# A change to a kernel

A Trainium2 kernel in Tile for eight cores. Each change is traced through the code before it is run; then its result is given, and at the end why.

## The inputs

From the reference program:

~~~python
D_MODEL = 1024
BATCH = 1
SEQ = 256
DEPTH = 2
GRID_W = 64
CTX_LEN = 256
N_EVEN = (DEPTH + 1) // 2
N_ODD = DEPTH // 2
HEAD_DIM = 64
ATTN_HEADS = 8
KV_HEADS = 2
GQA_GROUP = ATTN_HEADS // KV_HEADS
WINDOW = 128
ATTN_BLOCK = 128
ROPE_BASE = 10000.0
GMLP_GROUPS = 8
GMLP_DIM = 64
CHUNK = 128
Q_W = ATTN_HEADS * HEAD_DIM
KV_W = KV_HEADS * HEAD_DIM
A_W = GMLP_GROUPS * GMLP_DIM
IN_W = Q_W + 2 * KV_W + 2 * A_W
MIX_W = Q_W + A_W
POOL_WINDOWS = (2, 4, 8, 16)
POOL_GROUPS = 4
POOL_DIM = D_MODEL // POOL_GROUPS
PEER_HEADS = 8
PEER_NKEYS = 128
PEER_EXPERTS = PEER_NKEYS * PEER_NKEYS
PEER_TOPK = 16
PEER_DKEY = 256
PEER_DHALF = PEER_DKEY // 2
PEER_BLOCK = 128
N_MOD = 6
EPS = 1e-6
kernel_name = 'hybrid_swa_gmlp_pool_peer_dit'
_drawn_inputs = setup_float32
def setup_float32(seed: int = 0) -> dict:
    key = jax.random.key(0)
    ks = jax.random.split(key, 20)
    D = D_MODEL
    def nrm(k, shape, s):
        return jax.random.normal(k, shape, jnp.float32) * s
    return {
        'x': nrm(ks[0], (BATCH, SEQ, D), 1.0),
        'c': nrm(ks[1], (BATCH, D), 1.0),
        'ctx': nrm(ks[2], (BATCH, CTX_LEN, D), 1.0),
        'c_ctx': nrm(ks[3], (D,), 1.0),
        'mod_w': nrm(ks[4], (DEPTH, D, N_MOD * D), 0.5 * D ** -0.5),
        'mod_b': nrm(ks[5], (DEPTH, N_MOD * D), 0.02),
        'norm1_g': 1.0 + nrm(ks[6], (DEPTH, D), 0.02),
        'norm2_g': 1.0 + nrm(ks[7], (DEPTH, D), 0.02),
        'attn_in_w': nrm(ks[8], (N_EVEN, D, IN_W), D ** -0.5),
        'attn_out_w': nrm(ks[9], (N_EVEN, MIX_W, D), MIX_W ** -0.5),
        'attn_sink': nrm(ks[10], (N_EVEN, ATTN_HEADS), 0.5),
        'gmlp_w_s': nrm(ks[11], (N_EVEN, GMLP_GROUPS, CHUNK, CHUNK), CHUNK ** -0.5),
        'gmlp_b_s': 1.0 + nrm(ks[12], (N_EVEN, GMLP_GROUPS, CHUNK), 0.02),
        'pool_w': nrm(ks[13], (N_ODD, POOL_GROUPS, POOL_DIM, POOL_DIM), POOL_DIM ** -0.5),
        'pool_scale': 1.0 + nrm(ks[14], (N_ODD, D), 0.02),
        'peer_w_q': nrm(ks[15], (DEPTH, D, PEER_HEADS * PEER_DKEY), D ** -0.5),
        'peer_sub_keys': nrm(ks[16], (DEPTH, 2, PEER_NKEYS, PEER_DHALF), PEER_DHALF ** -0.5),
        'peer_down': nrm(ks[17], (DEPTH, PEER_EXPERTS, D), D ** -0.5),
        'peer_up': nrm(ks[18], (DEPTH, PEER_EXPERTS, D), 0.5),
        'final_g': 1.0 + nrm(ks[19], (D,), 0.02),
    }
def setup_float32(seed=0):
    import zlib
    import numpy as np
    out = dict(_drawn_inputs(seed))
    spreads = {}
    factors = {'ctx': 2.681,
     'norm1_g': 4.399,
     'norm2_g': 23.234,
     'attn_sink': 8.0,
     'gmlp_b_s': 18.407,
     'pool_scale': 24.411,
     'final_g': 7.947}
    for name, (base, spread) in spreads.items():
        noise = np.random.default_rng([zlib.crc32(name.encode()), seed]).standard_normal(out[name].shape)
        drawn = base * np.exp(spread * noise) if base else spread * noise
        out[name] = __import__('jax').numpy.asarray(drawn.astype(out[name].dtype))
    for name, factor in factors.items():
        out[name] = (out[name] * factor).astype(out[name].dtype)
    return out
def setup_inputs():
    return {k: jnp.asarray(v).astype(jnp.bfloat16) for k, v in setup_float32(0).items()}
~~~

## The kernel

This version passes the check below. Parts that the changes do not touch are left out, as marked.

~~~python
import numpy as np
import concourse.bass as bass
from concourse import mybir
BF = mybir.dt.bfloat16
F32 = mybir.dt.float32
U16 = mybir.dt.uint16
ACTF = mybir.ActivationFunctionType
ALU = mybir.AluOpType
AX = mybir.AxisListType
ENG = mybir.EngineType
GROUPS = [list(range(8))]
EPS = 1e-6
NEG = -3.0e38
C8 = ("core_a", "core_b", "hbm")
def input_shard_spec():
    return {
        "mod_w": (None, None, C8),
        "mod_b": (None, C8),
        "attn_sink": (None, C8),
        "gmlp_w_s": (None, C8, None, None),
        "gmlp_b_s": (None, C8, None),
        "peer_w_q": (None, None, C8),
        "peer_down": (None, C8, None),
        "peer_up": (None, C8, None),
    }
def _tables():
# ... lines 27 to 43 left out
    for m in range(128):
        if m % 32 < 16:
            b[m + 16, 512 + m] = -1.0
        else:
            b[m - 16, 512 + m] = 1.0
    sel = np.zeros((8, 128, 2, 32), np.float32)
# ... lines 50 to 60 left out
def kernel(tc, ins, outs):
    import ml_dtypes
    nc = tc.nc
    V, S, P, T = nc.vector, nc.scalar, nc.gpsimd, nc.tensor
# ... lines 65 to 71 left out
    NOSYNC = mybir.DependencyInfo(mybir.DependencyClass.NoSync, mybir.DependencyReason.DATA)
    SYNC = mybir.DependencyInfo(mybir.DependencyClass.Sync, mybir.DependencyReason.DATA)
    def load(out, in_, after=None, eng=None):
        d = (eng or nc.sync).dma_start(out=out, in_=in_)
        if after is not None:
            tc.add_manual_dep(d.ins, after.ins.name, SYNC, reason="pace")
        return d
    def pe():
        return tc.manual_schedule(engines={ENG.PE})
    def exchange(dst, src, repeat=None, rearrange=None):
        with tc.collective(replica_groups=GROUPS, shared_outs=[dst], sems=1) as cc:
            (recv,) = cc.sems
            inc = cc.remote_dma_broadcast_einops(dst, src, remote_sem=recv, repeat=repeat, rearrange=rearrange)
            cc.wait_inc(recv, inc, acquire=[dst])
    def gather(dst, src):
        exchange(dst, src, repeat="R p f -> S p R f")
    def a2a(dst, src):
        exchange(dst, src, rearrange="R P S F -> S P R F")
    def exp_tables(after=None):
        i = S.preload_act_table_set("natural_log_exp_and_others")
        if after is not None:
            tc.add_manual_dep(i.ins, after.ins.name, NOSYNC, reason="table order")
        return i
    def follow(i, after):
        tc.add_manual_dep(i.ins, after.ins.name, NOSYNC, reason="order")
        return i
    def order(*engines):
        return tc.manual_schedule(engines=set(engines))
    with tc.sbuf_pool(name="main", bufs=1) as mp, \
# ... lines 101 to 103 left out
        def ps(shape, dt=F32):
            return pp.tile(shape, dt, name="ps", tag="ps")
        wps = pp.tile([128, 512], F32, name="wps", tag="wps", bufs=1)
        wsrc = mp.tile([128, 512], BF, name="wsrc")
        V.memset(wsrc[:], 0.0)
        def warm(n, after=None):
            with pe():
                for k in range(n):
                    i = T.matmul(wps[:], lhsT=wsrc[:, 0:128], rhs=wsrc[:], start=True, stop=True)
                    if k == 0 and after is not None:
                        follow(i, after)
        def mt(shape, dt, name):
            return mp.tile(shape, dt, name=name)
# ... lines 117 to 149 left out
        def bc(ap2, n):
            return ap2.unsqueeze(2).to_broadcast([128, ap2.shape[1], n])
        def bd(ap2, k):
            return ap2.unsqueeze(1).to_broadcast([128, k, ap2.shape[1]])
        def mod_matmul(wt, p=None, js=range(6)):
            p = p or ps([128, 6, 4])
            with pe():
                for j in js:
                    for k in range(8):
                        T.matmul(p[:, j, :], lhsT=wt[:, k, j * 128:(j + 1) * 128], rhs=sc4[:, k, :], start=k == 0, stop=k == 7)
            return p
        def mod_finish(l, p):
            t = rp.tile([128, 6, 2], F32, name="mtmp", bufs=2)
            mb = bc(vec[:, 64 + 6 * l:70 + 6 * l], 2)
            V.tensor_tensor(t[:], p[:, :, 2:4], mb, ALU.add)
            return V.tensor_tensor(msend[l][:], p[:, :, 0:2], t[:], ALU.add)
        def mod_gather(l):
            gather(mall[l][:].rearrange("p (r j) c -> p r (j c)", r=8), msend[l][:].rearrange("p j c -> p (j c)"))
# ... lines 168 to 170 left out
        def et(shape, dt, name):
            return ep.tile(shape, dt, name=name, tag=tags.get(name, name))
# ... lines 173 to 176 left out
        cn_ = et([128, 2, 1024], BF, "cnat")
        def load_vec(t, r0, n, dst, eng=nc.sync, after=None):
            src = t[:, :].rearrange("a (b f) -> (a b) f", f=128) if len(t.shape) == 2 else t[:].rearrange("(b f) -> b f", f=128)
            load(dst[r0:r0 + n, :], src, eng=eng, after=after)
        load(xn_[:], ins["x"][0].rearrange("(a p) d -> p a d", p=128))
        load_vec(ins["c"], 0, 8, cvec_n)
        load_vec(ins["c_ctx"], 8, 8, cvec_n)
        load(idt[:], b_d[:, 0:128], eng=nc.scalar)
        load(mw[:, :, 0:384], msrc[:, :, 0:384])
        load_vec(ins["mod_b"], 64, 12, vec_n, nc.scalar)
# ... lines 187 to 193 left out
        def load_win(k, after=None):
            c0, base = wslices[k]
            load(win[:, :, c0:c0 + 64], w_src[:, :, bass.ds(base, 64)], after=after)
        for k in (4, 3):
            load_win(k)
        def modv(l, c, col=0):
            return mall[l][:, 8 * c:8 * c + 8, col]
        def a_of(l, c, g, col, name):
            a = mt([128, 8], F32, name)
            i = V.scalar_tensor_tensor(a[:], modv(l, c, col), 1.0, g, ALU.add, ALU.mult)
            return a, i
# ... lines 205 to 208 left out
        def load_down(l, c, after):
            t = stp.tile([128, 2, 1024], BF, name="nat", tag="nat")
            load(t[:], dn_src[l][:, 2 * c:2 * c + 2, :], after=after)
            stages[l].append(t)
        def load_up(l, c, after):
            load(up[:, 2 * c:2 * c + 2, :], up_src[l][:, 2 * c:2 * c + 2, :], after=after)
        def trans_pe(l, b):
            p = ps([128, 8, 128], BF)
            for d in range(8):
                T.transpose(p[:, d, :], stages[l][b // 2][:, b % 2, d * 128:(d + 1) * 128], ident)
            return p
        def evac(b, p, eng):
            if eng is S:
                S.copy(downT[:, b], p[:])
            else:
                V.tensor_copy(downT[:, b], p[:])
        def trans(l, b, eng):
            evac(b, trans_pe(l, b), eng)
        manual = order(ENG.PE, ENG.DVE, ENG.Activation)
        manual.__enter__()
        warm(8)
        xT = et([128, 8, 256], BF, "xT")
        for hf in range(2):
# ... lines 232 to 235 left out
            if hf:
                S.copy(xT[:, 4:8, :], p[:])
            else:
                V.tensor_copy(xT[:, 0:4, :], p[:])
        p = ps([128, 16], BF)
        T.transpose(p[:], cvec_n[:, :], idt[0:16, 0:16])
        V.tensor_copy(cvec[:], p[:])
        th = rp.tile([128, 16], F32, name="th")
# ... lines 244 to 249 left out
        sl = rp.tile([128, 16], F32, name="sl")
# ... lines 251 to 312 left out
        shc = modv(0, 0, 1)
        def hc_of(dt, eng):
            src = pct[dt // 4][:, dt % 4, :]
            if eng is S:
                S.activation(hc[:, dt, :], src, ACTF.Identity, bias=shc[:, dt:dt + 1], scale=A1c[:, dt:dt + 1])
            else:
                V.tensor_scalar(hc[:, dt, :], src, A1c[:, dt:dt + 1], shc[:, dt:dt + 1], ALU.mult, ALU.add)
        kw = dict(skip_group_check=True)
        def proj(dt):
            f, e = dt == 0, dt == 4
            for n, hx in enumerate((hh, hl)):
                s0, s1 = f and n == 0, e and n == 1
                T.matmul(b1[:], lhsT=win[:, dt, 192:320], rhs=hx[:, dt, :], start=s0, stop=s1, **kw)
                for a in range(2):
                    T.matmul(b2[:, a * 128:(a + 1) * 128], lhsT=hx[:, dt, a * 128:(a + 1) * 128], rhs=win[:, dt, 128:256], start=s0 and a == 0, stop=s1, **kw)
        def proj_qk(dt):
            T.matmul(b0[:], lhsT=win[:, dt, 0:128], rhs=hh[:, dt, :], start=dt == 0, stop=dt == 4, **kw)
# ... lines 330 to 337 left out
        def hf_of(dt):
            hfd[dt] = rp.tile([128, 256], F32, name="hf")[:]
            V.scalar_tensor_tensor(hfd[dt], xT[:, dt, :], A1[:, dt:dt + 1], rx[:], ALU.mult, ALU.mult)
        def hh_of(dt):
            S.activation(hh[:, dt, :], hfd[dt], ACTF.Identity, bias=sh[:, dt:dt + 1])
        def hl_of(dt):
            V.scalar_tensor_tensor(hl[:, dt, :], hfd[dt], sh[:, dt:dt + 1], hh[:, dt, :], ALU.add, ALU.subtract)
# ... lines 345 to 354 left out
        for hf_ in range(2):
            p = ps([128, 4, 256], BF)
            for d in range(4):
                for a in range(2):
                    T.transpose(p[:, d, a * 128:(a + 1) * 128], cnn[:, a, (hf_ * 4 + d) * 128:(hf_ * 4 + d + 1) * 128], ident)
            pct.append(p)
        hl_of(1)
        proj(1)
# ... lines 363 to 439 left out
        for a in range(2):
            st = rp.tile([128, V.BN_STATS_DIM], F32, name="bnst")
            V.bn_stats(st[:], vf[:, a, :])
            sts.append(st)
        for a in range(2):
            V.bn_aggr(ag[:, a, :], sts[a][:])
# ... lines 446 to 455 left out
        def row_max(a):
            V.reduce_max(zz[:, a:a + 1], sco[a][:], axis=AX.X)
            V.tensor_scalar(zz[:, 2 + a:3 + a], zz[:, a:a + 1], -0.125, sinkf[:, 1:2], ALU.mult, ALU.min)
            S.activation(pr[:, a, :], sco[a][:], ACTF.Exp, bias=zz[:, 2 + a:3 + a], scale=0.125, accum_out=zz[:, 4 + a:5 + a])
            S.activation(zz[:, 6 + a:7 + a], sinkf[:, 0:1], ACTF.Exp, bias=zz[:, 2 + a:3 + a])
# ... lines 461 to 482 left out
        for a in range(2):
# ... lines 484 to 487 left out
            if a:
                V.tensor_copy(pT[:, :, a * 128:(a + 1) * 128], p[:])
            else:
                S.copy(pT[:, :, a * 128:(a + 1) * 128], p[:])
        S.copy(csend[64:128, :, 0, :], catv)
        V.tensor_tensor(csend[64:128, :, 1, :], catv, csend[64:128, :, 0, :], ALU.subtract)
        po = ps([64, 256])
        for a in range(2):
            for kt in range(4):
                T.matmul(po[:, a * 128:(a + 1) * 128], lhsT=vall[:, kt, :], rhs=pT[:, kt, a * 128:(a + 1) * 128], start=kt == 0, stop=kt == 3)
        pov = po[:].rearrange("p (s t) -> p s t", s=8)
        S.copy(csend[0:64, :, 0, :], pov)
        pmark = V.tensor_tensor(csend[0:64, :, 1, :], pov, csend[0:64, :, 0, :], ALU.subtract)
        trans(0, 0, S)
        a2a(crecv[:], csend[:].rearrange("p s h t -> p s (h t)"))
        V.tensor_copy(xo[0][:], xT[:, :, bass.ds(pid * 32, 32)])
        V.tensor_copy(vec[:, 32:64], pvec[:, 32:64])
        A2 = [None, None]
        A2[0], a2mark = a_of(0, 4, vec[:, 32:40], 0, "A2_0")
        trans(0, 1, V)
        load(wq[:], wq_src[0], after=pmark)
        for c in range(3, 6):
            load_down(0, c, pmark)
        warm(4)
        py = [ps([128, 4, 64]) for _ in range(2)]
        for dt in range(8):
            for r in range(8):
                T.matmul(py[dt // 4][:, dt % 4, :], lhsT=wout[:, r, dt * 128:(dt + 1) * 128], rhs=crecv[:, r, :], start=r == 0, stop=r == 7)
        early_t = []
        def residual(xin, xout, py, g, fill):
            t2 = [rp.tile([128, 4, 32], F32, name="res%d" % k, bufs=1) for k in range(2)]
            sq = [rp.tile([128, 4, 32], BF, name="sq%d" % k, bufs=1) for k in range(2)]
            def mult(k):
                src = py[k][:]
                if src.shape[2] == 64:
                    V.tensor_reduce(t2[k][:], src.rearrange("p d (h t) -> p d t h", h=2), AX.X, ALU.add)
                    src = t2[k][:]
                V.tensor_tensor(t2[k][:], src, bc(g[:, 4 * k:4 * k + 4], 32), ALU.mult)
            def add(k):
                V.tensor_tensor(xout[:, 4 * k:4 * k + 4], t2[k][:], xin[:, 4 * k:4 * k + 4], ALU.add)
            def square(k):
                V.tensor_tensor(sq[k][:], xout[:, 4 * k:4 * k + 4], xout[:, 4 * k:4 * k + 4], ALU.mult)
            if py[0].shape[2] == 64:
                steps = ((mult, 0), (add, 0), (square, 0), (mult, 1), (add, 1), (square, 1))
            else:
                steps = ((mult, 0), (mult, 1), (add, 0), (add, 1), (square, 0), (square, 1))
            fill()
            for f, k in steps:
                f(k)
            return sq
        sqs = residual(xo[0], xo[1], py, modv(0, 2), lambda: early_t.extend((trans_pe(0, 2), trans_pe(0, 3))))
        manual.__exit__(None, None, None)
        early.__exit__(None, None, None)
        late = tc.sbuf_pool(name="late", bufs=1)
        lp = late.__enter__()
        manual = order(ENG.PE, ENG.DVE, ENG.Activation)
        manual.__enter__()
        ltags = {}
        def lt(shape, dt, name, **kw):
            return lp.tile(shape, dt, name=name, tag=ltags.get(name, name), **kw)
        mw1 = lt([128, 8, 768], BF, "mw1")
        w1p = lt([128, 4, 2, 256], BF, "poolw")
        marks = {}
        def norm_mod(x, A, sh, hi, fill=lambda: None):
            xa = rp.tile([128, 8, 32], F32, name="xa", bufs=2)
            h = rp.tile([128, 8, 32], F32, name="hmod", bufs=2)
            p = ps([128, 32])
            for dt in range(8):
                T.matmul(p[:], lhsT=ones[:], rhs=sqs[dt // 4][:, dt % 4, :], start=dt == 0, stop=dt == 7)
            va = rp.tile([128, 32], F32, name="va32", bufs=1)
            S.activation(va[:], p[:], ACTF.Ln, bias=epst[:], scale=1.0 / 1024)
            r = rp.tile([128, 32], F32, name="rstd32", bufs=2)
            S.activation(r[:], va[:], ACTF.Exp, scale=-0.5)
            V.tensor_tensor(xa[:], x[:], bc(A, 32), ALU.mult)
            fill()
            for k in (slice(0, 4), slice(4, 8)):
                V.tensor_tensor(xa[:, k], xa[:, k], bd(r[:], 4), ALU.mult)
                V.tensor_tensor(hi[k.start // 4][:], xa[:, k], bc(sh[:, k], 32), ALU.add)
            V.tensor_tensor(h[:], xa[:], bc(sh, 32), ALU.add)
            return h
        def peer(l, xin, xout, fill1, fill2, late_trans, closing, loads):
            h = norm_mod(xin, A2[l][:], modv(l, 3), hsh, fill1)
            V.tensor_tensor(hsl[:, 0:4], h[:, 0:4], hsh[0][:], ALU.subtract)
            loads["q"](V.tensor_tensor(hsl[:, 4:8], h[:, 4:8], hsh[1][:], ALU.subtract))
            dsts = [hrh[k][:].rearrange("p r d t -> p r (d t)") for k in range(2)] + [hrl[:].rearrange("p r d t -> p r (d t)")]
            with tc.collective(replica_groups=GROUPS, shared_outs=dsts, sems=3) as cc:
                for sem, dst, src in zip(cc.sems, dsts, (hsh[0], hsh[1], hsl)):
                    cc.remote_dma_broadcast_einops(dst, src[:].rearrange("p d t -> p (d t)"), remote_sem=sem, repeat="R p f -> S p R f")
                for sem, dst in zip(cc.sems, dsts):
                    cc.wait_inc(sem, 16, acquire=[dst])
            fill2()
            pq = [ps([128, 8, 32]) for _ in range(2)]
            qh = lp.tile([128, 2, 256], BF, name="qh", bufs=1)
            ql = lp.tile([128, 2, 256], BF, name="ql", bufs=1)
            for n in range(3):
                for hf in range(2):
                    for dt in (range(4), range(4, 8), range(8))[n]:
                        T.matmul(pq[hf][:], lhsT=wq[:, dt, hf * 128:(hf + 1) * 128], rhs=hrl[:, :, dt, :] if n == 2 else hrh[n][:, :, dt % 4, :],
                                 start=dt == 0 and n == 0, stop=dt == 7 and n == 2)
            for hf in range(2):
                pqv = pq[hf][:].rearrange("p r t -> p (r t)")
                S.copy(qh[:, hf, :], pqv)
                V.tensor_tensor(ql[:, hf, :], pqv, qh[:, hf, :], ALU.subtract)
            actv = lt([128, 16, 256], BF, "actv")
            pas = {}
            def act_block(i2, us=(0, 1)):
                pa = pas.setdefault(i2, None)
                if pa is None:
                    pa = pas[i2] = ps([128, 2, 8, 32])
                for u in us:
                    for dt in range(8):
                        T.matmul(pa[:, u], lhsT=downT[:, 2 * i2 + u, dt, :], rhs=hrh[dt // 4][:, :, dt % 4, :], start=dt == 0, stop=dt == 7)
                if us[-1] == 0:
                    return
                S.activation(actv[:, 2 * i2:2 * i2 + 2, :], pa[:].rearrange("p u r t -> p u (r t)"), ACTF.Gelu_apprx_tanh)
            act_block(0, (0,))
            psx = [ps([128, 2, 128]) for _ in range(2)]
            for hf in range(2):
                for tt in range(2):
                    for n, qq in enumerate((qh, ql)):
                        T.matmul(psx[hf][:, tt, :], lhsT=qq[:, hf, tt * 128:(tt + 1) * 128], rhs=keysT[l][:, hf, :], start=n == 0, stop=n == 1)
            v16 = lp.tile([128, 2, 2, 16], F32, name="v16", bufs=1)
            ix = lp.tile([128, 2, 2, 16], U16, name="ix", bufs=1)
            ixf = lp.tile([128, 2, 2, 17], BF, name="ixf", bufs=1)
            cand = lp.tile([128, 2, 17, 8], F32, name="cand", bufs=1)
            bv = lp.tile([128, 2, 16], F32, name="bv", bufs=1)
            pos = lp.tile([128, 2, 16], U16, name="pos", bufs=1)
            pab = lp.tile([128, 3, 2, 16], U16, name="pab", bufs=1)
            kab = lp.tile([128, 2, 2, 16], BF, name="kab", bufs=1)
            ge = lp.tile([128, 2, 16], F32, name="ge", bufs=1)
            zs = lp.tile([128, 3, 2], F32, name="zs", bufs=1)
            ds = lp.tile([128, 2, 3, 16], BF, name="ds", bufs=1)
            act_block(0, (1,))
            act_block(1)
            act_block(2)
            def top16(items):
                works = [rp.tile([128, it[2].shape[1]], F32, name="work%d" % it[2].shape[1], bufs=2) for it in items]
                for v, i, s_ in items:
                    V.max(v[:, 0:8], s_)
                for v, i, s_ in items:
                    V.max_index(i[:, 0:8], v[:, 0:8], s_)
                for (v, i, s_), w_ in zip(items, works):
                    V.match_replace(w_[:], v[:, 0:8], s_, NEG)
                for (v, i, s_), w_ in zip(items, works):
                    V.max(v[:, 8:16], w_[:])
                for (v, i, s_), w_ in zip(items, works):
                    V.max_index(i[:, 8:16], v[:, 8:16], w_[:])
            for hf in range(2):
                top16([(v16[:, tt, hf], ix[:, tt, hf], psx[hf][:, tt, :]) for tt in range(2)])
            V.tensor_tensor(cand[:, :, 0:2, :].rearrange("p t r c -> p t (r c)"), v16[:, :, 0, 0:1].to_broadcast([128, 2, 16]), v16[:, :, 1, :], ALU.add)
            V.tensor_tensor(cand[:, :, 2:17, :], v16[:, :, 0, 1:16].unsqueeze(3).to_broadcast([128, 2, 15, 8]),
                            v16[:, :, 1, 0:8].unsqueeze(2).to_broadcast([128, 2, 15, 8]), ALU.add)
            V.tensor_copy(ixf[:, :, :, 1:17], ix[:])
            top16([(bv[:, tt], pos[:, tt], cand[:, tt].rearrange("p a b -> p (a b)")) for tt in range(2)])
            V.tensor_tensor(ge[:], bv[:], bv[:, :, 0:1].to_broadcast([128, 2, 16]), ALU.subtract)
            S.activation(ge[:], ge[:], ACTF.Exp)
            act_block(3)
            late_trans()
            pm1 = mod_matmul(mw1) if l == 0 else None
            act_block(4)
            act_block(5, (0,))
            V.tensor_scalar(pab[:, 0], pos[:], 3, None, ALU.logical_shift_right)
            V.tensor_scalar(pab[:, 1], pos[:], 7, None, ALU.bitwise_and)
            V.tensor_copy(ixf[:, :, 0, 0:1], ix[:, :, 0, 0:1])
            V.tensor_copy(kab[:, 0], pab[:, 0])
            V.tensor_scalar(pab[:, 2], pab[:, 0], 1, 8, ALU.is_equal, ALU.mult)
            eqs = [lp.tile([128, 17 - hf, 2, 16], BF, name="eq%d" % hf, bufs=1) for hf in range(2)]
            def eq_(hf):
                n = 17 - hf
                V.tensor_tensor(eqs[hf][:].rearrange("p a t k -> p a (t k)"), iok[:, 0:n, :], bd(kab[:, hf].rearrange("p t k -> p (t k)"), n), ALU.is_equal)
            def pick(hf):
                n = 17 - hf
                eq = eqs[hf]
                V.tensor_tensor(eq[:], eq[:], ixf[:, :, hf, hf:17].rearrange("p t a -> p a t").unsqueeze(3).to_broadcast([128, n, 2, 16]), ALU.mult)
            def total(hf):
                with nc.allow_low_precision("indices below 128 are exact in bf16"):
                    V.tensor_reduce(ds[:, :, hf, :], eqs[hf][:].rearrange("p a t k -> p t k a"), AX.X, ALU.add)
            eq_(0)
            V.tensor_tensor(kab[:, 1], pab[:, 1], pab[:, 2], ALU.add)
            eq_(1)
            pick(0)
            pick(1)
            V.reduce_sum(zs[:, 0, :], ge[:], axis=AX.X)
            total(0)
            V.reciprocal(zs[:, 1, :], zs[:, 0, :])
            V.tensor_tensor(ds[:, :, 2, :], ge[:], bc(zs[:, 1, :], 16), ALU.mult)
            total(1)
            dr = lp.tile([128, 8, 2, 3, 16], BF, name="dr")
            gather(dr[:].rearrange("p r a x k -> p r (a x k)"), ds[:].rearrange("p a x k -> p (a x k)"))
            if l == 0:
                mod_finish(1, pm1)
                mod_gather(1)
            dx = lp.tile([128, 2, 3, 8, 16], BF, name="dx")
            dxm = V.tensor_copy(dx[:].rearrange("p a x r k -> p (a x) r k"), dr[:].rearrange("p r a x k -> p (a x) r k"))
            loads["dx"](dxm)
            pi = ps([128, 3, 32])
            for x in range(3):
                for tt in range(2):
                    T.matmul(pi[:, x, :], lhsT=dx[:, tt, x].rearrange("p r k -> p (r k)"), rhs=sel[:, tt, :], start=tt == 0, stop=tt == 1)
            fr = lp.tile([128, 3, 32], BF, name="fr", bufs=1)
            V.tensor_copy(fr[:], pi[:])
            act_block(5, (1,))
            grs, precvs = {}, {}
            ohs = {}
            def onehot(c, parts=((0, 1),), steps=range(3)):
                if c not in ohs:
                    ohs[c] = [lp.tile([128, 2, 128, 4], BF, name="o%d" % n, bufs=2) for n in (1, 2)]
                o1, o2 = ohs[c]
                for hs in parts:
                    h = slice(hs[0], hs[-1] + 1)
                    def f(x):
                        v = fr[:, x, 8 * c + 4 * hs[0]:8 * c + 4 * hs[-1] + 4]
                        return v.rearrange("p (h t) -> p h t", t=4).unsqueeze(2).to_broadcast([128, len(hs), 128, 4])
                    io = iot[:].unsqueeze(1).to_broadcast([128, len(hs), 128, 4])
                    for n in steps:
                        if n == 0:
                            V.tensor_tensor(o1[:, h], io, f(0), ALU.is_equal)
                        elif n == 1:
                            V.tensor_tensor(o2[:, h], io, f(1), ALU.is_equal)
                        else:
                            V.tensor_tensor(o1[:, h], o1[:, h], f(2), ALU.mult)
            gss = {}
            def build(c, halves=range(2)):
                o1, o2 = ohs[c]
                gs = gss.get(c)
                if gs is None:
                    gs = gss[c] = lp.tile([128, 128, 8], BF, name="gs", bufs=2)
                for h in halves:
                    pg = ps([128, 4, 128])
                    for u in range(4):
                        T.matmul(pg[:, u, :], lhsT=o2[:, h, :, u], rhs=o1[:, h, :, u], start=True, stop=True)
                    gm = S.copy(gs[:, :, 4 * h:4 * h + 4], pg[:].rearrange("p u i -> p i u"))
                if halves[-1] == 0:
                    return
                loads["g"](c, gm)
                dst, sem = grs[c][:].rearrange("p r i t -> p r (i t)"), cc.sems[c]
                inc = cc.remote_dma_broadcast_einops(dst, gs[:].rearrange("p (s i) t -> p s (i t)", s=8), remote_sem=sem, rearrange="R P S F -> S P R F")
                cc.wait_inc(sem, inc, acquire=[dst])
            ws, pus = {}, {}
            def weight(c, k):
                w_ = lp.tile([128, 16, 8, 8], BF, name="W", bufs=2)
                av = actv[:].rearrange("p i (r t) -> p i r t", r=8)[:, :, :, 8 * c:8 * c + 8]
                gv = grs[c][:].rearrange("p r i t -> p i r t")
                for e in (slice(0, 14), slice(14, 16)) if k == 0 else (slice(0, 16),):
                    wi = V.tensor_tensor(w_[:, e], av[:, e], gv[:, e], ALU.mult)
                loads["w%d" % k](wi)
                ws[c] = w_
            def upmm(c, d0, d1, blocks=range(16)):
                if d0 == 0 and blocks[0] == 0:
                    pus[c] = [ps([128, 4, 64]) for _ in range(2)]
                for dt in range(d0, d1):
                    for i in blocks:
                        T.matmul(pus[c][dt // 4][:, dt % 4, :], lhsT=up[:, i, dt * 128:(dt + 1) * 128], rhs=ws[c][:, i].rearrange("p r t -> p (r t)"),
                                 start=i == 0 and dt % 4 == 0, stop=i == 15, skip_group_check=True)
                if d1 == 8:
                    psend = lp.tile([128, 8, 8, 8], BF, name="psend", bufs=2)
                    for h in range(2):
                        marks[c] = S.copy(psend[:, :, 4 * h:4 * h + 4], pus[c][h][:].rearrange("p d (s t) -> p s d t", s=8))
                    precv = lp.tile([128, 8, 64], BF, name="precv", bufs=4)
                    a2a(precv[:], psend[:].rearrange("p s d t -> p s (d t)"))
                    precvs[c] = precv
            def finish(c):
                pz = ps([128, 8, 8])
                for r in range(8):
                    T.matmul(pz[:].rearrange("p d t -> p (d t)"), lhsT=ident, rhs=precvs[c][:, r, :], start=r == 0, stop=r == 7)
                t = rp.tile([128, 8, 8], F32, name="pres", bufs=2)
                V.tensor_tensor(t[:], pz[:], bc(modv(l, 5), 8), ALU.mult)
                t8 = slice(8 * c, 8 * c + 8)
                return V.tensor_tensor(xout[:, :, t8], t[:], xin[:, :, t8], ALU.add)
            c0, c1, c2, c3 = (0, 3, 1, 2) if l == 0 else (0, 1, 2, 3)
            onehot(c0, ((0,), (1,)))
            act_block(6, (0,))
            for c in range(4):
                grs[c] = lp.tile([128, 8, 16, 8], BF, name="gr", bufs=4)
            block = tc.collective(replica_groups=GROUPS, shared_outs=[grs[c][:].rearrange("p r i t -> p r (i t)") for c in range(4)], sems=4)
            cc = block.__enter__()
            build(c0, (0,))
            build(c0, (1,))
            act_block(6, (1,))
            onehot(c1)
            act_block(7)
            build(c1)
            onehot(c2, steps=(0, 1))
            weight(c0, 0)
            onehot(c2, steps=(2,))
            upmm(c0, 0, 2, range(14))
            upmm(c0, 0, 2, range(14, 16))
            upmm(c0, 2, 4)
            build(c2)
            onehot(c3)
            weight(c1, 1)
            upmm(c0, 4, 6)
            build(c3)
            block.__exit__(None, None, None)
            upmm(c0, 6, 8)
            exp_tables()
            upmm(c1, 0, 4)
            weight(c2, 2)
            upmm(c1, 4, 8)
            weight(c3, 3)
            upmm(c2, 0, 2)
            loads["f0"](finish(c0))
            upmm(c2, 2, 5)
            closing(finish, upmm)
        nop = lambda i: None
        def fill1_0():
            evac(2, early_t[0], S)
            evac(3, early_t[1], S)
            for b in (4, 5):
                trans(0, b, S)
        def fill2_0():
            for l in range(2):
                p = ps([128, 2, 128], BF)
                for h in range(2):
                    T.transpose(p[:, h, :], keys[:, l, h, :], ident)
                V.tensor_copy(keysT[l][:], p[:])
            for b in range(6, 12):
                trans(0, b, S if b in (8, 11) else V)
        def q_loads0(i):
            for c in range(6, 8):
                load_down(0, c, i)
            load(mw1[:], ins["mod_w"][1].rearrange("(k p) n -> p k n", p=128), after=i)
            for c in range(5):
                load_up(0, c, i)
        def dx_loads0(i):
            for c in range(5, 8):
                load_up(0, c, i)
        def g_loads0(c, i):
            if c == 0:
                load(wq[:], wq_src[1], after=i)
            elif c == 3:
                load(w1p[:], ins["pool_w"][0].rearrange("g (c p) e -> p g c e", p=128), after=i)
        def w0_loads0(i):
            load_down(1, 0, i)
        def w1_loads0(i):
            load_down(1, 1, i)
        def late0():
            for b in range(12, 16):
                trans(0, b, S)
        A1l = mt([128, 8], F32, "A1_1")
        G1 = lt([128, 8], F32, "G1")
        hedge = lt([128, 8, 2, 8], BF, "hedge")
        hrecv = lt([128, 10, 8, 2, 8], BF, "hrecv")
        hw = lt([128, 8, 48], F32, "hw")
        s2 = lt([128, 8, 47], F32, "s2")
        s4 = lt([128, 6, 45], F32, "s4")
        s8 = lt([128, 4, 41], F32, "s8")
        s16 = lt([128, 2, 33], F32, "s16")
        plh = lt([128, 8, 32], BF, "plh")
        nh1 = lt([128, 8, 32], BF, "nh1")
        h1 = hw[:, :, 8:40]
        P.memset(hrecv[:, 0], 0.0)
        P.memset(hrecv[:, 9], 0.0)
        def vectors1():
            V.scalar_tensor_tensor(A1l[:], modv(1, 1), 1.0, vec[:, 24:32], ALU.add, ALU.mult)
            A2[1], _ = a_of(1, 4, vec[:, 40:48], 0, "A2_1")
            V.tensor_tensor(G1[:], modv(1, 2), vec[:, 48:56], ALU.mult)
        def groups(t, c, step, n):
            return t.rearrange("p d (e t) -> p d e t", t=8)[:, :, c:c + (n - 1) * step + 1:step, :]
        def norm1(c, step, n):
            x = groups(xo[2][:], c, step, n)
            b4 = lambda a: a.unsqueeze(2).unsqueeze(3).to_broadcast([128, 8, n, 8])
            sq = rp.tile([128, 8, n, 8], BF, name="sqn%d" % n, bufs=1)
            hf = rp.tile([128, 8, n, 8], F32, name="hfn%d" % n, bufs=1)
            V.tensor_tensor(sq[:], x, x, ALU.mult)
            V.tensor_tensor(hf[:], x, b4(A1l[:]), ALU.mult)
            va = rp.tile([128, n, 8], F32, name="van%d" % n, bufs=1)
            def second():
                p = ps([128, n, 8])
                for dt in range(8):
                    T.matmul(p[:], lhsT=ones[:], rhs=sq[:, dt], start=dt == 0, stop=dt == 7)
                S.activation(va[:], p[:], ACTF.Ln, bias=epst[:], scale=1.0 / 1024)
                S.activation(va[:], va[:], ACTF.Exp, scale=-0.5)
                V.tensor_tensor(hf[:], hf[:], va[:].unsqueeze(1).to_broadcast([128, 8, n, 8]), ALU.mult)
                V.tensor_tensor(groups(h1, c, step, n), hf[:], b4(modv(1, 0)), ALU.add)
                for k in range(n):
                    V.scalar_tensor_tensor(groups(nh1[:], c + k * step, 1, 1)[:, :, 0], hf[:, :, k], -1.0, bc(modv(1, 0), 8), ALU.mult, ALU.subtract)
            return second
        def sums(lvl, a, b):
            src, dst, o, n = ((hw, s2, 0, 1), (s2, s4, 2, 2), (s4, s8, 2, 4), (s8, s16, 2, 8))[lvl]
            V.tensor_tensor(dst[:, :, a:b], src[:, o:, a:b], src[:, o:, a + n:b + n], ALU.add)
        def mean(g, a, b):
            sw = (s2, s4, s8, s16)[g]
            o = (7, 6, 4, 0)[g]
            V.tensor_tensor(plh[:, 2 * g:2 * g + 2, a:b], sw[:, 0:2, a + o:b + o], bd(cnt[:, g, a:b], 2), ALU.mult)
        def closing0(finish, upmm):
            vectors1()
            m = finish(3)
            load_down(1, 3, m)
            edges = norm1(0, 3, 2)
            upmm(1, 5, 8)
            edges()
            V.tensor_copy(hedge[:], groups(h1, 0, 3, 2))
            gather(hrecv[:, 1:9].rearrange("p r d e t -> p r (d e t)"), hedge[:].rearrange("p d e t -> p (d e t)"))
            upmm(2, 0, 5)
            finish(1)
            third = norm1(1, 1, 1)
            upmm(2, 5, 7)
            third()
            upmm(2, 7, 8)
            for c in range(4, 8):
                load_down(1, c, marks[2])
            for b in range(3):
                trans(1, b, S)
            hrd = hrecv[:].rearrange("p r d e t -> p r d (e t)")
            V.tensor_copy(hw[:, :, 0:8], hrd[:, bass.ds(pid, 1), :, 8:16].rearrange("p o d t -> p (o d) t"))
            V.tensor_copy(hw[:, :, 40:48], hrd[:, bass.ds(pid + 2, 1), :, 0:8].rearrange("p o d t -> p (o d) t"))
            sums(0, 0, 23)
            sums(0, 32, 47)
            sums(1, 0, 21)
            sums(1, 32, 45)
            sums(2, 0, 17)
            sums(2, 32, 41)
            sums(3, 0, 9)
            finish(2)
            fourth = norm1(2, 1, 1)
            mean(0, 0, 16)
            mean(0, 25, 32)
            mean(1, 0, 15)
            mean(1, 26, 32)
            mean(2, 0, 13)
            mean(2, 28, 32)
            mean(3, 0, 9)
            fourth()
        peer(0, xo[1], xo[2], fill1_0, fill2_0, late0, closing0,
             {"q": q_loads0, "dx": dx_loads0, "g": g_loads0, "w0": w0_loads0, "w1": w1_loads0, "w2": nop, "w3": nop, "f0": lambda i: load_down(1, 2, i)})
        for b in (3, 4, 5):
            trans(1, b, S)
        py = [ps([128, 4, 32]) for _ in range(2)]
        def pool_mm(n, src):
            for g in range(4):
                for e in range(2):
                    for c in range(2):
                        T.matmul(py[g // 2][:, 2 * (g % 2) + e, :], lhsT=w1p[:, g, c, e * 128:(e + 1) * 128], rhs=src[:, 2 * g + c, :],
                                 start=n == 0 and g % 2 == 0 and e == 0 and c == 0, stop=n == 1 and c == 1, skip_group_check=True)
        pool_mm(0, nh1)
        trans(1, 6, S)
        sums(0, 23, 32)
        sums(1, 21, 32)
        mean(0, 16, 25)
        sums(2, 17, 32)
        mean(1, 15, 26)
        sums(3, 9, 32)
        mean(2, 13, 28)
        mean(3, 9, 32)
        pool_mm(1, plh)
        sqs = residual(xo[2], xo[3], py, G1[:], lambda: early_t.append(trans_pe(1, 7)))
        def fill1_1():
            evac(7, early_t[2], S)
            for b in (8, 9):
                trans(1, b, S)
        def fill2_1():
            for b in (10, 11):
                trans(1, b, V)
            warm(3)
        def late1():
            for b in range(12, 16):
                trans(1, b, S)
        def q_loads1(i):
            for c in range(8):
                load_up(1, c, i)
        def rows(c, n):
            m = 8 * n
            t8 = slice(8 * c, 8 * c + m)
            x = xo[4][:, :, t8]
            sq = rp.tile([128, 8, m, 4], BF, name="sqo%d" % n, bufs=1)
            ob = rp.tile([128, 2, m, 4], BF, name="ob%d" % n, bufs=1)
            x4 = x.unsqueeze(3).to_broadcast([128, 8, m, 4])
            V.tensor_tensor(sq[:], x4, x4, ALU.mult)
            V.tensor_tensor(ob[:].rearrange("p e t q -> p q e t"), x.rearrange("p (q e) t -> p q e t", e=2),
                            vec[:, 56:64].rearrange("p (q e) -> p q e", e=2).unsqueeze(3).to_broadcast([128, 4, 2, m]), ALU.mult)
            p1 = ps([4 * m, 1])
            for dt in range(8):
                T.matmul(p1[:], lhsT=sq[:, dt].rearrange("p t q -> p (t q)"), rhs=ones[:, 0:1], start=dt == 0, stop=dt == 7)
            p = ps([4 * m, 2, 128], BF)
            for e in range(2):
                T.transpose(p[:, e, :], ob[:, e].rearrange("p t q -> p (t q)"), ident)
            rs = rp.tile([4 * m, 1], F32, name="rso%d" % n, bufs=1)
            S.activation(rs[:], p1[:], ACTF.Ln, bias=epst[0:4 * m, :], scale=1.0 / 1024)
            S.activation(rs[:], rs[:], ACTF.Exp, scale=-0.5)
            on = rp.tile([4 * m, 256], BF, name="on%d" % n, bufs=1)
            V.tensor_scalar(on[:], p[:].rearrange("p e d -> p (e d)"), rs[:], None, ALU.mult)
            oall = downT[0:4 * m, 2 * n:2 * n + 2].rearrange("p a b c -> p (a b c)").rearrange("p (r f) -> p r f", r=8)
            return on, oall, t8, m
        def store(parts):
            with tc.collective(replica_groups=GROUPS, shared_outs=[q[1] for q in parts], sems=2) as cc:
                for sem, (on, oall, _, _) in zip(cc.sems, parts):
                    cc.remote_dma_broadcast_einops(oall, on[:], remote_sem=sem, repeat="R p f -> S p R f")
                for sem, (_, oall, _, _) in zip(cc.sems, parts):
                    cc.wait_inc(sem, 16, acquire=[oall])
            dst = outs[0][0].rearrange("(r p) (q f) -> (p q) r f", p=32, q=4)
            for k, (_, oall, t8, m) in enumerate(parts):
                load(dst[4 * t8.start:4 * t8.stop], oall, eng=nc.scalar if k else nc.sync)
        def closing1(finish, upmm):
            upmm(2, 5, 8)
            finish(1)
            upmm(3, 0, 5)
            finish(2)
            upmm(3, 5, 8)
            first = rows(0, 3)
            finish(3)
            store((first, rows(3, 1)))
        peer(1, xo[3], xo[4], fill1_1, fill2_1, late1, closing1, {"q": q_loads1, "dx": nop, "g": lambda c, i: None, "w0": nop, "w1": nop, "w2": nop, "w3": nop, "f0": nop})
        manual.__exit__(None, None, None)
        late.__exit__(None, None, None)
~~~

## The check

Each version is built for the chip and then run in the instruction-level simulator with its race detector on. The run must end, and the outputs must be finite and agree with the reference within bounds. A version can fail by a data race, a semaphore race, a deadlock, NaN or inf, wrong values, a read of memory that it has not written, or a refusal by the build. The simulator fills memory that was never written with NaN and refuses most reads of bytes that still belong to an earlier tile. Tile gives a tile its slot at its first write; tiles of one tag take their slots in the order in which the code first writes them, while other ready work may be reordered; a deadlock over slots is found when the kernel is built.

## Change 1, to the kernel above

~~~diff
--- before.py
+++ after.py
@@ -703,7 +703,7 @@
                         if n == 0:
                             V.tensor_tensor(o1[:, h], io, f(0), ALU.is_equal)
                         elif n == 1:
-                            V.tensor_tensor(o2[:, h], io, f(1), ALU.is_equal)
+                            (P if parts == ((0,), (1,)) and hs == (1,) else V).tensor_tensor(o2[:, h], io, f(1), ALU.is_equal)
                         else:
                             V.tensor_tensor(o1[:, h], o1[:, h], f(2), ALU.mult)
             gss = {}
@@ -921,7 +921,6 @@
                         T.matmul(py[g // 2][:, 2 * (g % 2) + e, :], lhsT=w1p[:, g, c, e * 128:(e + 1) * 128], rhs=src[:, 2 * g + c, :],
                                  start=n == 0 and g % 2 == 0 and e == 0 and c == 0, stop=n == 1 and c == 1, skip_group_check=True)
         pool_mm(0, nh1)
-        trans(1, 6, S)
         sums(0, 23, 32)
         sums(1, 21, 32)
         mean(0, 16, 25)
@@ -931,9 +930,11 @@
         mean(2, 13, 28)
         mean(3, 9, 32)
         pool_mm(1, plh)
+        early_t.append(trans_pe(1, 6))
         sqs = residual(xo[2], xo[3], py, G1[:], lambda: early_t.append(trans_pe(1, 7)))
         def fill1_1():
-            evac(7, early_t[2], S)
+            evac(6, early_t[2], S)
+            evac(7, early_t[3], S)
             for b in (8, 9):
                 trans(1, b, S)
         def fill2_1():
~~~

### Trace

1. The diff in order.
 - `onehot`: the `n == 1` compare goes to `P` when `parts == ((0,), (1,))` and `hs == (1,)`. It reads `iot` and `fr` and writes `o2[:, 1:2]` (tag `o2`, bufs=2).
 - `trans(1, 6, S)` after `pool_mm(0, nh1)` goes. It used a `ps` tile, `stages[1][3]` and `downT[:, 6]`.
 - `early_t.append(trans_pe(1, 6))` comes after `pool_mm(1, plh)`, using a `ps` tile.
 - `fill1_1` evacuates `early_t[2]` to block 6 and `early_t[3]` to block 7.

2. Which calls reach `P`? `onehot(c0, ((0,), (1,)))` makes two trips. On the first, `hs=(0,)`, so V does all three steps. On the second, `hs=(1,)`, so V does steps 0 and 2 and P does step 1. `onehot(c1)`, `onehot(c2, ...)` and `onehot(c3)` have parts `((0, 1),)`, so the test is false. That is one P instruction per layer.

3. Are the operands legal for GpSimd? With c0=0, `v = fr[:, 1, 4:8]` becomes [128,1,128,4] by a stride-0 axis. `io` and `o2[:, 1:2]` have the same shape. `fr` comes from `lp` and is copied there from PSUM tile `pi` by V; `o2` is from `lp` too. The Trainium skill's PSUM page bars GpSimd from PSUM, but neither `fr` nor `o2` is there. The allocation of `iot` is left out, yet its name and use in V compares do not suggest PSUM, which holds matmul results here. `is_equal` yields 0 or 1, exact in bf16, so the engine's fp32 arithmetic gives the same result.

4. Could P read `fr` early, or could PE read `o2` early? `V.tensor_copy(fr[:], pi[:])` is the writer, and P reads that tile, so the tracked dependency puts a semaphore between DVE and Pool. `build(c0, (1,))` reads `lhsT=o2[:, h, :, u]` with h=1, the half P wrote; its read-after-write edge now points at Pool. Half 0 remains V's and is disjoint. P is outside `order(ENG.PE, ENG.DVE, ENG.Activation)`, which leaves its position to the scheduler but removes no data edge.

5. Reuse of `o2`: c0 takes one slot, c1 the other, c2 reuses c0's. The release of c0's tile depends on all its accessors, P and the eight matmuls included, so V's c2 write waits. In the next layer the P write again follows slot release. No uncovered access remains.

6. Neighbours on Pool: can the new instruction create a cycle? It waits for `iot`, `fr` and its slot. `fr` follows the earlier `gather(dr...)`, complete before the `block` collective sends. Those sends need `gs`, which needs this compare; nothing it needs lies behind them. The bytes of `fr` were written by DVE rather than by an earlier Pool instruction, so the Q7 stale-read warning does not bite for `fr`. The port pair shared with DVE costs time by the SBUF page; it is a lock held for one instruction, so neither side waits indefinitely.

7. Indices of `early_t`. Layer 0's residual extends it by blocks 2 and 3: entries 0 and 1. The new append is entry 2 (block 6). The residual's lambda runs at `fill()` and appends entry 3 (block 7). `fill1_1` runs later, inside `norm_mod`, and reads 2 and 3 as named. Both exist.

8. PSUM slots: the `ps` count is in lines left out. Is a higher peak made? In layer 1, two `py`, blocks 6 and 7, then the norm's `p` give five tiles. Layer 0 has two `py`, blocks 2 and 3, then `p`: also five, and its `py` tiles of [128,4,64] fp32 each take one bank as well. Each transpose is 8*128*2 = 2048 bytes, one bank. On ACT, `Ln` and `Exp` need only `p`; evacuations 6 and 7 follow, before blocks 8 and 9. V's `py` reads come before the norm's multiply. Neither chain waits on a later slot, and the layer-0 sequence is matched tile for tile.

9. Stage slots: `stages[1][3]` is loaded in `closing0`; its last reader was block 7's transpose after `pool_mm(1)` and still is. Its release is unmoved.

10. `downT[:, 6]`: layer 0 reads it in `act_block(3)`, long before. Layer 1 now writes it in `fill1_1`, before layer 1's `act_block(3)` reads it. The final `oall` over blocks 6:8 comes after those reads, in `closing1`. Nothing between `pool_mm(0)` and `fill1_1` reads block 6.

11. The riskiest access is P's write of `o2[:, 1:2]`, closed by the tracked read in `build(c0, (1,))`. The moved transpose keeps its values and slot pattern. The remaining doubt is builder acceptance of this compare on GpSimd. The forecast is a pass.

Verdict before the run: it passes the check (chance of passing: 86 in 100).

### Result

The version was refused by the build.

~~~text
AssertionError: tensor_tensor on nc.gpsimd: is_equal with in0 dt.bfloat16, in1 dt.bfloat16 and out dt.bfloat16 has no Pool-engine datapath: with a floating-point out the Pool engine runs only pow, or add, subtract and mult on floating-point inputs (neuron-cc: NCC_IBIR766 "the Pool engine only supports pow/add/subtract/mult for float TensorTensor", or NCC_IXCG966 / NCC_IXCG083 when in0 is a 32- or 64-bit integer); use nc.vector.tensor_tensor
~~~

## Trying a fix

The build refuses `is_equal` on `nc.gpsimd`: in0, in1 and out are all bfloat16, and with a floating-point out the Pool engine runs only pow, or add, subtract and mult on floating-point inputs. The changed `n == 1` line of `onehot` is the source. For `hs == (1,)` it compares `io` with `f(1)` into the BF tile `o2`. Step 3 checked memory and values, not the operation. The repair can give Pool one allowed step of the same half. Step 2, `o1[:, h]` times `f(2)`, is a mult of bfloat16 inputs to a bfloat16 out, and `build(c0, (1,))` reads its result as it read the compare's. Moving the engine choice there keeps one Pool instruction per layer and needs no new tile. No other printed line puts a compare on `P`.

~~~diff
--- before.py
+++ after.py
@@ -704,7 +704,7 @@
                             V.tensor_tensor(o1[:, h], io, f(0), ALU.is_equal)
                         elif n == 1:
-                            (P if parts == ((0,), (1,)) and hs == (1,) else V).tensor_tensor(o2[:, h], io, f(1), ALU.is_equal)
+                            V.tensor_tensor(o2[:, h], io, f(1), ALU.is_equal)
                         else:
-                            V.tensor_tensor(o1[:, h], o1[:, h], f(2), ALU.mult)
+                            (P if parts == ((0,), (1,)) and hs == (1,) else V).tensor_tensor(o1[:, h], o1[:, h], f(2), ALU.mult)
             gss = {}
             def build(c, halves=range(2)):
~~~

The mult is on the message's allowed list. DVE writes `o1[:, 1:2]`, Pool scales it in place, and PE reads it, each through a tracked tile. Zero or one times a bfloat16 factor is exact. The new risks are the in-place access on Pool and the longer DVE to Pool to PE chain. The refusal may also have hidden a fault in the moved block 6 transpose, but five live `ps` tiles match layer 0. A pass is likely. Chance of passing: 90 in 100.

The patched version passed the check.

The pass confirms that the build takes the bf16 mult on Pool, and that this version, not run on a chip, computes right values. The patch cures the fault without adding order by hand. It gives up the compare on Pool: DVE keeps both compares, and Pool takes the mult of the same half. The mult of the first half has the same operation and dtypes, but it was not tried on Pool. The moved block 6 transpose passed together with the Pool mult.

## Why change 1 failed

The rule comes from the build's message: the Pool engine's `tensor_tensor` takes only certain pairs of operation and dtypes, and a compare with a floating-point output is not among them. Before the change every step of `onehot` was issued on `V`, so no line asked Pool for one.

On a chip. The build refuses this version, so no program exists and nothing reaches a chip.

The trace in hindsight. Step 3 went wrong. It asked whether the operands are legal for GpSimd, then tested memory space, shape and exactness: "`is_equal` yields 0 or 1, exact in bf16, so the engine's fp32 arithmetic gives the same result." That takes for granted that Pool has an `is_equal` with a bf16 output, and exactness cannot show it. The pair to check stood in the code: `ALU.is_equal` and an `o2` allocated as `BF`.

Step 11 named the doubt, "builder acceptance of this compare on GpSimd", yet left it unexamined at 86 percent.

The counts hold: one Pool compute per layer in `onehot`, 2048 bytes per partition for a bf16 transpose tile, `early_t` entries 2 and 3. Steps 7 to 10 concern lines that the patched version keeps, and its pass agrees with them. Steps 4 to 6 reason about a compare that was never built; the pass bears on them only through the mult that took its place on Pool.

To carry over. When a change moves a `tensor_tensor` from the vector engine to Pool, check the ALU operation together with the input and output dtypes, not only memory and shape: by this message a floating-point output admits only pow, or add, subtract and mult on floating-point inputs, so a bf16 `is_equal` is refused.
